# A change to a kernel

A Trainium2 kernel in raw Bass. Each change is traced through the code before it is run; then its result is given, and at the end why.

## The inputs

From the reference program:

~~~python
D_MODEL = 1024
BATCH = 1
SEQ = 1024
DEPTH = 2
GRID_W = 64
CTX_LEN = 256
MIX_WIDTH = 2 * D_MODEL
S5_WIDTH = MIX_WIDTH // 2
RG_WIDTH = MIX_WIDTH - S5_WIDTH
IN_WIDTH_EVEN = 2 * S5_WIDTH + 2 * RG_WIDTH
S5_GROUP = 16
S5_GROUPS = S5_WIDTH // S5_GROUP
S5_STATE = 64
S5_CHUNK = 128
RG_HEADS = 4
RG_HEAD_DIM = RG_WIDTH // RG_HEADS
RG_C = 8.0
CONV_W = 4
ML_WIDTH = MIX_WIDTH
IN_WIDTH_ODD = 2 * ML_WIDTH
ML_HEADS = 4
ML_HEAD_DIM = ML_WIDTH // ML_HEADS
ML_QKV_BLOCK = 4
ML_CHUNK = 64
EPS = 1e-6
kernel_name = 'hybrid_s5_rglru_mlstm_prefix_dit'
~~~

The reference program's inputs, by name, type and shape:

~~~text
x: float32 [1, 1024, 1024]
c: float32 [1, 1024]
ctx: float32 [1, 256, 1024]
c_ctx: float32 [1024]
norm_g: float32 [2, 1024]
mod_w: float32 [2, 1024, 3072]
mod_b: float32 [2, 3072]
final_g: float32 [1024]
e_w_in: float32 [1, 1024, 4096]
e_w_out: float32 [1, 2048, 1024]
s5_a_re: float32 [1, 2, 64, 64]
s5_a_im: float32 [1, 2, 64, 64]
s5_log_dt: float32 [1, 2, 64]
s5_b_re: float32 [1, 2, 64, 64, 16]
s5_b_im: float32 [1, 2, 64, 64, 16]
s5_c_re: float32 [1, 2, 64, 16, 64]
s5_c_im: float32 [1, 2, 64, 16, 64]
s5_d: float32 [1, 1024]
s5_glu_w: float32 [1, 1024, 1024]
s5_glu_b: float32 [1, 1024]
rg_conv_w: float32 [1, 4, 1024]
rg_conv_b: float32 [1, 1024]
rg_wa: float32 [1, 2, 4, 256, 256]
rg_ba: float32 [1, 2, 1024]
rg_wx: float32 [1, 2, 4, 256, 256]
rg_bx: float32 [1, 2, 1024]
rg_lam: float32 [1, 2, 1024]
o_w_in: float32 [1, 1024, 4096]
o_w_out: float32 [1, 2048, 1024]
ml_conv_w: float32 [1, 4, 2048]
ml_conv_b: float32 [1, 2048]
ml_wq: float32 [1, 512, 4, 4]
ml_wk: float32 [1, 512, 4, 4]
ml_wv: float32 [1, 512, 4, 4]
ml_w_if: float32 [1, 2, 3, 2048, 8]
ml_b_if: float32 [1, 2, 8]
ml_norm_g: float32 [1, 2048]
ml_skip: float32 [1, 2048]
~~~

## The kernel

This version passes the check below. Parts that the changes do not touch are left out, as marked.

~~~python
import math
from contextlib import ExitStack
import concourse.bass as bass
import concourse.mybir as mybir
F32 = mybir.dt.float32
F32R = mybir.dt.float32r
ALU = mybir.AluOpType
ACT = mybir.ActivationFunctionType
AX = mybir.AxisListType
P = 128
BANK = 512
D = 1024
DT = D // P
CTX, LAT = 256, 1024
TOK = CTX + LAT
# ... lines 16 to 19 left out
G, ST, HC = 64, 64, 16
T = 8
NJ = TOK // T
NJC = CTX // T
GB = 4
NB = G // GB
SL = T + 2
LAG = 2 * T - 1
PARTS = [(0, 0), (0, 1), (1, 0)]
RH, RD = 4, 256
# ... lines 30 to 59 left out
MID_SIGNALS = {"h_low": ("diag0", 1), "diag_ready": ("h_low", DT), "u_wh": ("mod0_in0", 16), "scale_row0": ("mod0_in1", 16), "u_wl": ("mod_cols", 1), "u_wd": ("sq_sum", DT - 1), "u_last": ("u_wd", 2),
    "h_back": ("mod_row", 5), "h_back2": ("par_ready", 2), "scale_row": ("scale0", 1), "sq_total": ("u_last", DT), "sq_added": ("h_back", 5), "ss_mm1": ("u_wl", DT - 2),
    "xcv_stored0": ("mod0_in2", 16), "z_stored0": ("mod0_in3", 16), "z_stored1": ("mod0_in4", 16),
    "gs_w0": ("u_w0", 64), "gs_w1": ("u_w1", 64), "glu_g0": ("rows_in", 16 * 15), "glu_g1": ("x_in", 16 * 5), "y_high": ("par_t", 3),
    "y_low": ("csig", 1), "ao_high": ("h_back2", 3), "ao_low": ("s5_nat", 1), "bo_high": ("s5_at", 1), "bo_low": ("s5_bct", 4),
    "glu_wh": ("s5_bt", 16), "glu_wl": ("s5_ct", 16), "eo_wh": ("s5_dt", 1), "eo_wl": ("s5_dar", 1), "xt_in0": ("s5_mag", 1),
    "xt_in1": ("s5_ang", 1), "gs_mm0": ("s5_sin", 1), "gs_mm1": ("lam_abs", 1), "gs_ev0": ("lam_exp", 1), "gs_ev1": ("lam_ready", 1),
    "gs_ev2": ("u_mm0", 4), "gs_stored0": ("u_mm1", 3), "gs_stored1": ("u_ev0", 4), "glu_sz1": ("u_ev1", 4),
    "y_in0": ("consts", 4), "y_in1": ("sq_ready0", DT), "y_in2": ("nt_ready0", 2 * DT), "y_in3": ("rms0", 1),
    "bo_in0": ("y_in0", 16), "bo_in1": ("y_in1", 16), "bo_in2": ("y_in2", 16), "bo_in3": ("y_in3", 16),
    "wo_in3": ("rg_dir", 4 * RH), "wo_gated": ("rg_bo", 2 * RH), "wo_high": ("rg_at", 12 * RH), "wo_low": ("rg_om", 4 * RH), "mb_in0": ("rg_sq", 4 * RH),
    "mb_in1": ("rg_sg", 2 * RH), "mb_high": ("rg_gw", 64 * RH), "mb_low": ("eg_ready", 2 * NB), "xb2_in0": ("v_ev", NB), "xb2_in1": ("v_mid", NB),
    "grow_in": ("s5_tables", 1), "fin_mm": ("pool_g", NB), "fin_sq": ("s5_in", 128), "fin_rms": ("xt_spilled", 16), "fin_y": ("xc_ready", 2 * RH),
    "bn": ("u_stored0", 64), "rs": ("u_stored1", 64),
    "mod1_row": ("scan", 4 * NJ + 1), "mod1_cols": ("scan_v", 4 * NJ + 1), "cs_wide": ("al_ready", 1),
    "gsel_zero": ("mod1_row", 2), "gsel_ready": ("bi_zero", 1), "gquad_ready": ("cs_wide", 2), "gates_spread": ("mod1_cols", 1)}
def build(nc, A, out):
    with ExitStack() as ctx:
# ... lines 78 to 85 left out
        def sem(name):
            name = lineage(name)[0]
            if name not in sems:
                sems[name] = ctx.enter_context(nc.semaphore(name))
            return sems[name]
        def past(name, n):
            return sem(name), n + lineage(name)[1]
# ... lines 93 to 96 left out
        def mm(o, lhsT, rhs, k, n):
            return nc.tensor.matmul(o, lhsT, rhs, start=(k == 0), stop=(k == n - 1))
        AR0 = -(-nc.sbuf_base // 32) * 32
        AR = sb("arena", 47520)
        ps = ctx.enter_context(nc.psum_tensor("ps", [P, 8, BANK], F32))
        psf = ps[:, :, :].rearrange("p b c -> p (b c)")
        ps3 = [psf[:, 3 * s * BANK:3 * s * BANK + TOK] for s in range(2)]
        def at(o, n):
            return AR[:, o:o + n]
        HTo, XTo, WZo, YTo, RB = 0, 10240, 10240, 20480, 30848
# ... lines 107 to 121 left out
        W0 = -(-nc.sbuf_base // 32) * 32
        W = sb("weights", 2048)
# ... lines 124 to 130 stand in the diff
        MODU = [(1, k, 1024 * h, 1024) for k in range(DT) for h in range(2)]
# ... lines 132 to 137 stand in the diff
        sq0, sq_sum0 = at(RB + 8192, 2 * TOK).rearrange("p (s t) -> p s t", s=2), at(RB + 8192 + 2 * TOK, TOK)
        rsc0, diag0 = at(RB + 15232, NBLK), at(RB + 8192, TOK).rearrange("p (b c) -> p b c", c=P)
        ntmp = [[at(RB + 8192 + (3 + q) * TOK, TOK) for q in range(2)],
                [over(f"norm_tmp{q}", TOK, AR0 + 4 * (YTo + 5152 + q * TOK), F32)[:, :] for q in range(2)]]
# ... lines 142 to 149 left out
        y_d = dram("y_chunks", [DT, P, TOK])
        v_d = dram("s5_lags", [G, HC, LAG * HC])
        g_d = dram("s5_out_maps", [NB, P, GB * 2 * SL * HC])
        gs_d = dram("glu_gates", [DT, P, TOK])
        bo_d = dram("rg_out", [DT, P, TOK])
# ... lines 155 to 186 left out
        ew_in = A["e_w_in"][0].rearrange("(k p) (m n) -> m p k n", p=P, n=P)
        glu_v = A["s5_glu_w"][0].rearrange("(k p) (m n) -> m p k n", p=P, n=P)
        ew_out = A["e_w_out"][0].rearrange("(h k p) (m n) -> h m p k n", p=P, n=P, h=2)
        def rb(o, n):
            return at(RB + o, n)
# ... lines 192 to 210 left out
        scanP = sb("s5_scan_tmp", 256)
        SH, HG = NJ // RH, G // 2
# ... lines 213 to 222 stand in the diff
        Fg = rb(0, 2560).rearrange("p (s n) -> p s n", s=2)
        Fgv = [Fg[:, s].rearrange("p (g r k h) -> p g r k h", g=GB, r=2, h=HC) for s in range(2)]
        Mb = rb(2560, 1024).rearrange("p (s g c) -> p s g c", s=2, g=GB)
# ... lines 226 to 231 left out
        IT = rb(7692, 2 * TOK).rearrange("p (s t) -> p s t", s=2)
        AT = rb(10252, 2 * TOK).rearrange("p (s t) -> p s t", s=2)
        TT = rb(12812, CV)
# ... lines 235 to 257 stand in the diff
        GWv = GW[:, :].rearrange("p (d m k n) -> p d m k n", d=2, m=2, k=2)
        K1 = 41088
# ... lines 260 to 428 left out
        def _(sp):
            def modulation_in(c):
                c0, n = MODC[c]
                sp.dma_start(modw[c], mod_v[0][:, :, c0:c0 + n]).then_inc(sem(f"mod0_in{c}"), 16)
# ... lines 433 to 438 left out
            for s in range(2):
                sp.dma_start(Wv[:, s], ew_in[s:s + 1].rearrange("m p k n -> p (m k) n")).then_inc(sem(f"u_w{s}"), 16)
            sp.wait_ge(*past("xt_ready", 24))
            sp.dma_start(xt_d, at(XTo, DT * TOK)).then_inc(sem("xt_spilled"), 16)
            for m in range(2, DT):
                sp.wait_ge(*past("u_wh", m - 1))
                sp.wait_ge(*(past("u_wd", 2) if m < 4 else past("u_wl", m - 3)))
                sp.dma_start(Wv[:, m % 2], ew_in[m:m + 1].rearrange("m p k n -> p (m k) n")).then_inc(sem(f"u_w{m % 2}"), 16)
            sp.wait_ge(*past("u_mm0", 4))
            sp.wait_ge(*past("u_last", DT))
            with nc.allow_non_contiguous_dma(reason="a thousand skip coefficients"):
                sp.dma_start(dcol, A["s5_d"][0].rearrange("(g h) -> h g", h=HC)).then_inc(sem("s5_in"), 16)
            for s in range(2):
                sp.wait_ge(*past(f"u_stored{s}", 64))
# ... lines 453 to 474 stand in the diff
            def map_rows(i, z):
                for s in range(2):
# ... lines 477 to 479 left out
                    sp.dma_start(Fu[:, s], u_b[bass.ds(GB * b, GB)].rearrange("g q j -> q g j")).then_inc(sem(f"f_in{s}"), 16)
                    for g in range(GB):
                        sp.dma_start(Mb[:, s, g], m_d[bass.ds(GB * b + g, 1)]).then_inc(sem(f"f_in{s}"), 16)
            for s in range(2):
# ... lines 484 to 490 stand in the diff
            with sp.Fori(0, NB // 4 - 1) as i:
# ... lines 492 to 508 stand in the diff
            with sp.Fori(1, DT // 2) as i:
                for s in range(2):
                    sp.wait_ge(*past("glu_wl", 2 * i + (s - 1)))
                    sp.dma_start(Wv[:, s], glu_v[bass.ds(2 * i + s, 1)].rearrange("m p k n -> p (m k) n")).then_inc(sem(f"glu_w{s}"), 16)
                    sp.wait_ge(*past("glu_ao", 2 * i + (s - 1)))
                    sp.dma_start(GS[s], gs_d[bass.ds(2 * i + s, 1)].rearrange("o p t -> p (o t)")).then_inc(sem(f"glu_g{s}"), 16)
            def mix_weights(h, i):
                for s in range(2):
                    sp.dma_start(Wv[:, s], ew_out[h, bass.ds(2 * i + s, 1)].rearrange("m p k n -> p (m k) n")).then_inc(sem(f"eo_w{s}"), 16)
# ... lines 518 to 522 left out
                sp.dma_start(XT[:, 4 * q:4 * q + 4], xt_d.rearrange("p (k t) -> p k t", k=DT)[:, 4 * q:4 * q + 4]).then_inc(sem(f"xt_in{q}"), 16)
# ... lines 524 to 530 stand in the diff
                        sp.wait_ge(*past("eo_wl", 2 * i + (DT * h + s - 1)))
                        sp.dma_start(Wv[:, s], ew_out[h, bass.ds(2 * i + s, 1)].rearrange("m p k n -> p (m k) n")).then_inc(sem(f"eo_w{s}"), 16)
            def input_weight(i, s):
                sp.wait_ge(*past(f"xz_split{s}", i))
                sp.dma_start(Wv[:, s], ow_in[bass.ds(2 * i + s, 1)].rearrange("m p k n -> p (m k) n")).then_inc(sem(f"xz_w{s}"), 16)
            sp.wait_ge(*past("eo_wl", MT))
            for s in range(2):
                sp.dma_start(Wv[:, s], ow_in[s]).then_inc(sem(f"xz_w{s}"), 16)
# ... lines 539 to 660 left out
        def _(pe):
# ... lines 662 to 727 left out
            for m in range(2, DT):
                i, s = m // 2, m % 2
                pe.wait_ge(*past("u_wl", m - 1))
# ... lines 731 to 748 left out
            with pe.Fori(0, NB // 2) as i:
                for s in range(2):
# ... lines 751 to 753 left out
                    for r in range(2):
                        for g in range(GB):
                            if r == 1 and g == GB - 1:
                                pe.wait_ge(*past(f"g_ready{s}", i + 1))
                                pe.wait_ge(*past("v_mid", b + 1))
                                pe.wait_ge(*past("v_ev", b))
# ... lines 760 to 770 left out
                    pe.wait_ge(*past(f"ub_in{s}", 16 * i + 16))
                    pe.wait_ge(*past("wz_a", b))
# ... lines 773 to 789 stand in the diff
                pe.wait_ge(*past("rg_gw", 64 * i + 64))
                pe.wait_ge(*past("xc_ready", 2 * i + 2))
                for u in range(4):
                    d, s = u // 2, u % 2
                    for m in range(2):
                        pe.wait_ge(*past(f"rg_ev{m}", 6 * i + (2 + u)))
                        for t0, n in SEGS:
# ... lines 797 to 804 stand in the diff
                    pe.wait_ge(*past(f"gs_w{z}", 16 * i + 16))
                    pe.wait_ge(*past(f"gs_ev{j}", 2 * i + z))
                    for k in range(DT):
                        last = mm(ps[:, 4 + j, 0:n], Wv[:, z, k], HT[:, k, t0:t0 + n], k, DT)
# ... lines 809 to 815 stand in the diff
                pe.wait_ge(*past(f"y_ev{s}", 2 * i + z))
                for g in range(GB):
                    o = ps[:, 2 * s + g // 2, NJ * (g % 2):NJ * (g % 2) + NJ]
                    mm(o, Mb[:, s, g], Fu[:, s, g], 0, 3)
                    for r in range(2):
                        last = mm(o, Fgv[s][:, g, r, 1:1 + T, :].rearrange("p k h -> p (k h)"), Zb[:, s, r, g], 1 + r, 3)
                last.then_inc(sem(f"f_mm{s}"), 1)
            def modulation_unit(n):
# ... lines 824 to 833 left out
                last.then_inc(sem(f"mod1_mm{n % 3}"), 1)
            def modulation_columns():
                quads = ident[:, :].rearrange("p (g c) -> p g c", g=MQ)[:, :, 0:2]
                for z, x, c, n in ((0, 0, 0, 4), (0, MN, 16, 4), (1, 0, 32, 4), (1, MN, 64, 3)):
                    for t in range(2):
                        o = ps[:, 7, c:c + 4 * n].rearrange("p (g t w) -> p g t w", t=2, w=2)[:, :, t]
# ... lines 840 to 846 stand in the diff
                        gate_rows(i + z, 1 - z, ((0, 2), (1,))[s])
                        outputs(i, z, s)
            for z in range(2):
                for s in range(2):
# ... lines 851 to 857 stand in the diff
                        last = mm(o[:, t0:t0 + w], wp[:, a, k], xs[b][:, k, t0:t0 + w], 3 * k + q, 3 * n)
# ... lines 859 to 861 left out
            for j in range(3):
                pe.wait_ge(*past(f"gs_ev{j}", DT))
            with pe.Fori(0, DT // 2) as i:
                for s in range(2):
                    pe.wait_ge(*past("glu_wl", 2 * i + (s + 1)))
                    pe.wait_ge(*past(f"glu_sz{s}", i))
# ... lines 868 to 885 left out
            def mix(h, i, s):
                xs, low = ((AOs, "ao_low"), (BOs, "bo_low"))[h]
                pe.wait_ge(*past("eo_wl", 2 * i + (DT * h + s + 1)))
                pe.wait_ge(*past(f"eo_ev{s}", 2 * i + DT * h))
                for k in range(DT):
# ... lines 891 to 900 stand in the diff
            for h in range(2):
                with pe.Fori(1 - h, DT // 2) as i:
# ... lines 903 to 1151 left out
        def _(act):
# ... lines 1153 to 1167 left out
                    nc.scalar.activation(rsc0, ps[:, 6, 0:NBLK], ACT.Sqrt, bias=cols[:, 0:1], scale=1.0 / D).then_inc(sem("rms0"), 1)
# ... lines 1169 to 1250 left out
            def state_inputs(i, s):
# ... lines 1252 to 1258 left out
                    last.then_inc(sem(("wz_a", "wz_v")[r]), 1)
                act.wait_ge(*past("v_ev", b + 1))
                act.dma_start(v_d[bass.ds(GB * b, GB)].rearrange("g h c -> h g c"),
                              Vs.rearrange("p g i h -> p g (i h)")).then_inc(sem("v_stored"), 16)
# ... lines 1263 to 1276 left out
            with act.Fori(0, RH) as i:
                act.wait_ge(*past("rg_bo", 2 * i))
                for s in range(2):
                    act.wait_ge(*past(f"rg_pmm{s}", 2 * i + 1))
                    nc.scalar.activation(xrp[:, s, 1:1 + CTX], ps3[s][:, 0:CTX], ACT.Copy)
                    nc.scalar.activation(xrp[:, s, LOFF + 1:LOFF + 1 + LAT], ps3[s][:, CTX:TOK], ACT.Copy).then_inc(sem(f"rg_ev{s}"), 1)
                act.wait_ge(*past("xc_ready", 2 * i + 2))
                for s in range(2):
                    act.wait_ge(*past(f"rg_pmm{s}", 2 * i + 2))
# ... lines 1286 to 1289 left out
                for u in range(4):
# ... lines 1291 to 1293 left out
                    for m, (dst, c0) in enumerate(((RT, C_BA), (IT, C_BX))):
                        act.wait_ge(*past(f"rg_gmm{m}", 4 * i + (u + 1)))
# ... lines 1296 to 1298 left out
                    act.wait_ge(*past("rg_ev0", 6 * i + (3 + u)))
                    nc.scalar.activation(AT[:, s], RT[:, s], ACT.Exp, scale=lamc[:, bass.ds(2 * i + (8 * d + s), 1)]).then_inc(sem("rg_at"), 1)
                    act.wait_ge(*past("rg_at", 12 * i + (3 * u + 1)))
                    if u:
                        act.wait_ge(*past("rg_om", 4 * i + u))
# ... lines 1304 to 1327 stand in the diff
            def modulation_taken(z):
# ... lines 1329 to 1335 stand in the diff
                        gate_rows(i + z, 1 - z, ((0, 2), (1,))[s])
                        outputs(i, z, s)
            modulation_taken(0)
            for z in range(2):
# ... lines 1340 to 1352 stand in the diff
            act.wait_ge(*past("bi_zero", 1))
            def mixer_weights(t):
# ... lines 1355 to 1359 left out
                    act.dma_start(WIF[t - 3][:, :, d], A["ml_w_if"][0, d, t - 3].rearrange("(t p) n -> p t n", p=P)).then_inc(sem("ml_in"), 16)
                if t == 3:
# ... lines 1362 to 1372 stand in the diff
            def glu_gates(i, s):
                t = 2 * i + s
                act.wait_ge(*past(f"glu_g{s}", 16 * i + 16))
                nc.scalar.activation(AF32[:, bass.ds(t, 1)].rearrange("p k t -> p (k t)"), GS[s], ACT.Sigmoid).then_inc(sem("glu_sg"), 1)
# ... lines 1377 to 1413 stand in the diff
                                     X2[:, bass.ds(2 * i + s, 1)].rearrange("p k t -> p (k t)"), ACT.Square).then_inc(sem("sq_ready1"), 1)
            act.wait_ge(*past("eo_mm0", 1))
            mix_weight_high(1, 0)
# ... lines 1417 to 1453 left out
            nc.scalar.activation(xmp[:, 0, LOFF + 1:LOFF + 1 + LAT], ps3[0][:, CTX:TOK], ACT.Copy).then_inc(sem("xm_ev"), 1)
            act.wait_ge(*past("xz_mm1", 1))
            nc.scalar.activation(xmp[:, 1, 1:1 + CTX], psP[1][0], ACT.Copy)
            nc.scalar.activation(xmp[:, 1, LOFF + 1:LOFF + 1 + LAT], psL[1], ACT.Copy).then_inc(sem("xm_ev"), 1)
# ... lines 1458 to 1467 left out
            def high(o, x, name, scale=1.0):
                nc.scalar.activation(o, x, ACT.Copy, scale=scale).then_inc(sem(name), 1)
# ... lines 1470 to 1624 left out
        def _(dve):
# ... lines 1626 to 1798 left out
            def state_maps(i, s):
# ... lines 1800 to 1810 left out
                V.tensor_tensor(xo(Xw[s][1]), pw(PWE[:, :, 1]), bb(BB[:, 0]), ALU.mult).then_inc(sem(f"x_ready{s}"), 1)
            def lag_matrices(i, s, n):
# ... lines 1813 to 1815 left out
                dve.wait_ge(*past("v_stored", 16 * b))
                bank = [ps[0:HC, 6 + d].rearrange("p (g k h) -> p g k h", g=GB, h=HC) for d in range(2)]
                V.tensor_copy(Vs[:, :, 0:T], bank[1])
                V.tensor_copy(Vs[:, :, T:LAG], bank[0][:, :, 1:T])
                V.tensor_tensor(vtmp, bank[1][:, :, T - 1], Dg[:, gs], ALU.add).then_inc(sem("dve_chain"), 1)
# ... lines 1821 to 1826 stand in the diff
                V.tensor_tensor(HT[:, k], HTs[0][:, k].bitcast(F32), HLOW[:, k].bitcast(F32), ALU.add).then_inc(sem("h_back"), 1)
# ... lines 1828 to 1841 left out
            dve.wait_ge(*past("e_mm0", NB // 2))
            dve.wait_ge(*past("e_mm1", NB // 2))
            dve.wait_ge(*past("wz_a", NB))
            dve.wait_ge(*past("wz_v", NB))
            dve.wait_ge(*past("lam_ready", 1))
            V.memset(WZ[:, 0, :, HG:G], 0.0).then_inc(sem("scan_v"), 1)
# ... lines 1848 to 1850 left out
            with dve.Fori(0, RH) as i:
# ... lines 1852 to 1868 left out
                dve.wait_ge(*past("rg_bo", 2 * i))
# ... lines 1870 to 1898 left out
                def recurrence(u):
                    d, s = u // 2, u % 2
                    dve.wait_ge(*past("rg_sq", 4 * i + (u + 1)))
                    if u == 0:
                        dve.wait_ge(*past("bo_stored", 16 * i))
                    ilink(V.tensor_tensor(IT[:, s], IT[:, s], RT[:, s], ALU.mult))
                    if d == 0:
                        V.tensor_tensor_scan(HH[:, s], AT[:, s], IT[:, s], 0.0, ALU.mult, ALU.add).then_inc(sem("rg_dir"), 1)
                    else:
# ... lines 1908 to 1911 left out
                        V.tensor_tensor(HH[:, s], HH[:, s], RT[:, s], ALU.add).then_inc(sem("rg_dir"), 1)
                        dve.wait_ge(*past("rg_dir", 4 * i + (3 + s)))
                        V.tensor_tensor(HH[:, s], HH[:, s], SG[:, s], ALU.mult).then_inc(sem("rg_bo"), 1)
# ... lines 1915 to 1919 left out
            dve.wait_ge(*past("rg_bo", 2 * RH))
            dve.wait_ge(*past("scan", 4 * NJ + 1))
            dve.wait_ge(*past("scan_v", 4 * NJ + 1))
            with dve.Fori(0, NB // 2) as i:
                for s in range(2):
# ... lines 1925 to 1930 left out
                    V.tensor_copy(Zb[bk, s, :, :, NJC:NJ][:, :, :, ::-1], take(bk, slice(NJC, NJ))).then_inc(sem(f"z_ready{s}"), 1)
            def low(o, x, h, name):
                V.tensor_tensor(o, x, h.bitcast(F32), ALU.subtract).then_inc(sem(name), 1)
            def weight_low(kind, s, t):
                dve.wait_ge(*past(f"{kind}_wh", t + 1))
                low(WPs[s][:, 1], Wv[:, s], WPs[s][:, 0], f"{kind}_wl")
            def glu_mixed(i, s):
                t = 2 * i + s
                dve.wait_ge(*past("glu_sg", t + 1))
                ao = AF32[:, bass.ds(t, 1)]
                V.tensor_tensor(GS[s], GS[s], ao.rearrange("p k t -> p (k t)"), ALU.mult).then_inc(sem("glu_ev"), 1)
                dve.wait_ge(*past(f"glu_sz{s}", i + 1))
                V.tensor_tensor(SZ, SZ, YF32[:, bass.ds(t, 1)].rearrange("p k t -> p (k t)"), ALU.mult).then_inc(sem("glu_ev"), 1)
# ... lines 1944 to 1965 stand in the diff
                if h == 0:
# ... lines 1967 to 1978 left out
            def folded(t, z, n):
                dve.wait_ge(*past("fold_mm", t + 1))
                dve.wait_ge(*past(f"cq_stored{z}", 16 * n))
                V.tensor_copy(cqs[:, z], ps[:, 7, P:2 * P])
# ... lines 1983 to 1989 stand in the diff
            folded(0, 0, 0)
            weight_low("eo", 1, 3)
            with dve.Fori(1, DT // 2 - 1) as i:
# ... lines 1993 to 2125 left out
            def low(o, x, h, name):
                V.tensor_tensor(o, x, h.bitcast(F32), ALU.subtract).then_inc(sem(name), 1)
# ... lines 2128 to 2180 left out
            def head(i, last_head):
                k_ = [0]
                first = isinstance(i, int) and i == 0
# ... lines 2184 to 2318 left out
        def _(pool):
# ... lines 2320 to 2326 left out
            for m in range(2, DT):
                pool.wait_ge(*past("u_wh", m + 1))
                GP.tensor_tensor(wu[m][:, 1], Wv[:, m % 2], wu[m][:, 0].bitcast(F32), ALU.subtract).then_inc(sem("u_wl"), 1)
            for k in (1, 3, 5):
                pool.wait_ge(*past("u_last", k + 1))
                GP.tensor_tensor(HT[:, k], HTs[0][:, k].bitcast(F32), HLOW[:, k].bitcast(F32), ALU.add).then_inc(sem("h_back2"), 1)
# ... lines 2333 to 2353 left out
            pool.wait_ge(*past("wz_a", NB))
            pool.wait_ge(*past("wz_v", NB))
# ... lines 2356 to 2359 left out
            with pool.Fori(0, NJ) as i:
# ... lines 2361 to 2365 left out
                pool.wait_ge(*past("scan", 4 * i + 3))
                GP.tensor_tensor(s1, s1, s2, ALU.add).then_inc(sem("scan"), 1)
# ... lines 2368 to 2387 stand in the diff
            GP.memset(bmask, 1.0).then_inc(sem("bm"), 1)
# ... lines 2389 to 2425 left out
            def input_weight(i, s):
# ... lines 2427 to 2429 left out
                GP.tensor_tensor(WXs[s][:, 0], Wv[:, s], ones[:, :].unsqueeze(1).to_broadcast([P, DT, P]), ALU.mult).then_inc(sem("w_high"), 1)
# ... lines 2431 to 2530 left out
def kernel(**inputs):
# ... lines 2532 to 2536 left out
    arrays, A = {}, {}
    for name, a in inputs.items():
        a = np.ascontiguousarray(a)
        arrays[f"in_{name}"] = a
        A[name] = nc.dram_tensor(f"in_{name}", a.shape, _mybir.dt.from_np(a.dtype), kind="ExternalInput").ap()
# ... lines 2542 to 2544 left out
~~~

## The check

Each version is built for the chip and then run in the instruction-level simulator with its race detector on. The run must end, and the outputs must be finite and agree with the reference within bounds. A version can fail by a data race, a semaphore race, a deadlock, NaN or inf, wrong values, a read of memory that it has not written, or a refusal by the build. The simulator fills memory that was never written with NaN and refuses most reads of bytes that still belong to an earlier tile. The race detector takes semaphore waits and drains, with what follows from them, as order. Queue order serves between TensorE's matmuls and transposes, except in the row-tile case below; on another engine it does not order a compute instruction's write after an earlier compute instruction's read, whatever the distance. It also counts as data races, when nothing orders them, two engines on one PSUM bank and 32-partition quadrant, reads included; two matmuls from different row tiles of one tiling mode into one bank and quadrant; and two Pool instructions in which different Q7 cores both read or both write the same 16 partitions, the cores being counted from each operand's start partition. A wait on an engine's compute instruction covers its earlier compute instructions. Most reads of SBUF or PSUM bytes last written under another tensor's name are refused, padding included.

## Change 1, to the kernel above

~~~diff
--- before.py
+++ after.py
@@ -124,7 +124,7 @@
         Wv = W[:, :].rearrange("p (s k n) -> p s k n", s=2, k=DT)
         GW0 = -(-nc.sbuf_base // 32) * 32
         GW = sb("weights2", 2048)
-        modw1 = [GW[:, 0:1024], GW[:, 1024:2048], at(42112, 1024)]
+        modw1 = [at(o, 1024) for o in (44928, 45952, 42112)]
         mod1_rows = [at(43136 + 512 * z, 512) for z in range(2)]
         csw = at(44160, DT * 32).rearrange("p (k c) -> p k c", k=DT)
         MQ, MN = 4, 256
@@ -132,6 +132,7 @@
         for k in range(DT):
             MODU += [(1, k, 2048, 1024), (0, k, 2304, 768)]
         MU1 = 2 * DT
+        MODN = [2] * (NB // 2) + [3] * 5 + [1, 0, 0]
         def over(name, n, offset, dtype=F32R):
             return nc.alloc_sbuf_tensor_at(name, [P, n], dtype, offset=offset)
         squares = at(XTo, DT * TOK).rearrange("p (s t) -> p s t", s=DT)
@@ -213,10 +214,10 @@
         SPs = [[scanP[:, 128 * h + 64 * v:128 * h + 64 * v + 64].rearrange("p (r g) -> p r g", r=2) for v in range(2)] for h in range(2)]
         nat = rb(14336, 1280).rearrange("p (v q) -> p v q", q=64)
         Eg = rb(15616, 1024).rearrange("p (r g c) -> p r g c", r=2, g=GB)
-        Ub = GW[:, 0:1280].rearrange("p (s g j) -> p s g j", s=2, g=GB)
-        Vs = W[0:HC, 0:GB * LAG * HC].rearrange("p (g i h) -> p g i h", g=GB, h=HC)
-        Dg = W[0:HC, 960:960 + G * HC].rearrange("p (g h) -> p g h", h=HC)
-        dcol = W[0:HC, 1984:1984 + G]
+        Ub = [W[:, o:o + 640].rearrange("p (g j) -> p g j", g=GB) for o in (0, 1408)]
+        Vs = GW[0:HC, 0:GB * LAG * HC].rearrange("p (g i h) -> p g i h", g=GB, h=HC)
+        Dg = GW[0:HC, 960:960 + G * HC].rearrange("p (g h) -> p g h", h=HC)
+        dcol = GW[0:HC, 1984:1984 + G]
         u_b = u_d.rearrange("k (g h) (s j) -> (k g) (h s) j", h=HC, s=T)
         y_b = y_d.rearrange("k (g h) (t j) -> (k g) t h j", h=HC, t=T)
         u_stage = at(XTo, 2 * TOK).rearrange("p (z s j) -> p z s j", z=2, s=T)
@@ -235,23 +236,24 @@
         HH = rb(14095, 2 * TOK).rearrange("p (s t) -> p s t", s=2)
         SG = rb(0, 2 * TOK).rearrange("p (s t) -> p s t", s=2)
         lt = scanP[:, 0:96].rearrange("p (v c) -> p v c", v=6)
-        BBs = GW[:, 1280:1536]
+        BBs = W[:, 640:896]
         BBv = BBs.rearrange("p (s r h g) -> p s r h g", s=2, r=2, h=HC)
         sa = at(XTo + 4608, 384).rearrange("p (v r g) -> p v r g", v=3, r=2)
         tB = at(XTo + 2560, 2048).rearrange("p (r h g) -> p r h g", r=2, h=HC)
         pg1 = rb(3840, 640)
         nident = rb(11264, P)
-        Xw = [[rb(4480, 512), GW[:, 1536:2048]], [rb(4992, 512), rb(3328, 512)]]
+        Xw = [[rb(4480, 512), W[:, 896:1408]], [rb(4992, 512), rb(3328, 512)]]
         AO = rb(0, DT * TOK).rearrange("p (k t) -> p k t", k=DT)
         YT = at(YTo, DT * TOK).rearrange("p (k t) -> p k t", k=DT)
+        gst0 = GW[:, 0:TOK]
         gst = rb(8704, 2 * TOK).rearrange("p (s t) -> p s t", s=2)
         SZ, *GS = [over(f"glu_tmp{q}", TOK, AR0 + 4 * (RB + 10240 + q * TOK), F32)[:, :] for q in range(3)]
         def parts(name, offsets):
             return [over(f"{name}_part{q}", DT * TOK, AR0 + 4 * o)[:, :].rearrange("p (k t) -> p k t", k=DT) for q, o in enumerate(offsets)]
-        YTs = parts("y", (HTo, XTo))
+        YTs = parts("y", (XTo, YTo))
         AOs = parts("ao", (HTo, RB))
         BOs = parts("bo", (HTo, YTo))
-        YF32, AF32 = [over(f"{n}_full", DT * TOK, AR0 + 4 * o, F32)[:, :].rearrange("p (k t) -> p k t", k=DT) for n, o in (("y", YTo), ("ao", RB))]
+        YF32, AF32, BF32 = [over(f"{n}_full", DT * TOK, AR0 + 4 * o, F32)[:, :].rearrange("p (k t) -> p k t", k=DT) for n, o in (("y", HTo), ("ao", RB), ("bo", YTo))]
         WPs = [over(f"out_weight_parts{z}", 2048, o)[:, :].rearrange("p (q k n) -> p q k n", q=2, k=DT) for z, o in enumerate((GW0, AR0 + 4 * 44928))]
         m_d = bass.AP(v_d.tensor, 0, [[HC * LAG * HC, G], [LAG * HC, HC], [HC, T], [1, P]])
         vtmp = rb(11392, GB * HC)[0:HC].rearrange("p (g h) -> p g h", g=GB)
@@ -453,22 +455,27 @@
             with sp.Fori(0, NB // 2) as i:
                 for s in range(2):
                     sp.wait_ge(*past(f"e_mm{s}", i))
-                    sp.dma_start(Ub[:, s], u_b[bass.ds(GB * (2 * i + s), GB)].rearrange("g q j -> q g j")).then_inc(sem(f"ub_in{s}"), 16)
-            sp.wait_ge(*past("v_stored", 16 * NB))
-            sp.wait_ge(*past("e_mm0", NB // 2))
-            sp.wait_ge(*past("e_mm1", NB // 2))
-            with sp.Fori(0, RH) as i:
-                for s in range(2):
-                    sp.wait_ge(*past(f"rg_pmm{s}", 2 * i))
-                    sp.dma_start(Wv[:, s], ew_in[bass.ds(2 * i + 16 + s, 1)].rearrange("m p k n -> p (m k) n")).then_inc(sem(f"rg_w{s}"), 16)
+                    sp.dma_start(Ub[s], u_b[bass.ds(GB * (2 * i + s), GB)].rearrange("g q j -> q g j")).then_inc(sem(f"ub_in{s}"), 16)
+            def branch_out(i):
+                sp.wait_ge(*past("rg_bo", 2 * i + 2))
+                sp.dma_start(bo_d[2 * i:2 * i + 2].rearrange("s p t -> p s t"), HH).then_inc(sem("bo_stored"), 16)
+            sp.wait_ge(*past("v_mm1", NB // 2))
+            for i in range(RH):
+                for s in range(2):
+                    sp.wait_ge(*(past(f"rg_pmm{s}", 2 * i) if i else past(f"e_mm{s}", NB // 2)))
+                    sp.dma_start(Wv[:, s], ew_in[2 * i + 16 + s:2 * i + 17 + s].rearrange("m p k n -> p (m k) n")).then_inc(sem(f"rg_w{s}"), 16)
+                if i:
+                    branch_out(i - 1)
+                else:
+                    sp.wait_ge(*past("v_stored", 16 * NB))
                 for s in range(2):
                     sp.wait_ge(*past(f"rg_gmm{s}", 4 * i))
                 for d in range(2):
                     for m, name in enumerate(("rg_wa", "rg_wx")):
-                        sp.dma_start(GWv[:, d, m], A[name][0, d, bass.ds(i, 1)].rearrange("o (k p) n -> p (o k) n", p=P)).then_inc(sem("rg_gw"), 16)
+                        sp.dma_start(GWv[:, d, m], A[name][0, d, i:i + 1].rearrange("o (k p) n -> p (o k) n", p=P)).then_inc(sem("rg_gw"), 16)
                 for s in range(2):
                     sp.wait_ge(*past(f"rg_pmm{s}", 2 * i + 1))
-                    sp.dma_start(Wv[:, s], ew_in[bass.ds(2 * i + 24 + s, 1)].rearrange("m p k n -> p (m k) n")).then_inc(sem(f"rg_w{s}"), 16)
+                    sp.dma_start(Wv[:, s], ew_in[2 * i + 24 + s:2 * i + 25 + s].rearrange("m p k n -> p (m k) n")).then_inc(sem(f"rg_w{s}"), 16)
             def gate_weight(i, z):
                 sp.wait_ge(*past(f"gs_mm{z}", 3 * i))
                 sp.dma_start(Wv[:, z], ew_in[bass.ds(2 * i + 8 + z, 1)].rearrange("m p k n -> p (m k) n")).then_inc(sem(f"gs_w{z}"), 16)
@@ -484,7 +491,7 @@
                 sp.wait_ge(*past(f"rg_pmm{s}", 2 * RH))
             for z in range(2):
                 gate_weight(0, z)
-            sp.wait_ge(*past("rg_bo", 2 * RH))
+            branch_out(RH - 1)
             sp.wait_ge(*past("g_stored0", 16 * NB // 2))
             sp.wait_ge(*past("g_stored1", 16 * NB // 2))
             map_rows(0, 0)
@@ -492,17 +499,20 @@
                 for z in range(2):
                     gate_weight(i + 1, z)
                     map_rows(i + z, 1 - z)
+            def glu_weight(s):
+                sp.wait_ge(*past(f"gs_mm{s}", 12))
+                sp.dma_start(Wv[:, s], glu_v[s]).then_inc(sem(f"glu_w{s}"), 16)
+            glu_weight(0)
             map_rows(NB // 4 - 1, 1)
-            for z in range(2):
-                sp.wait_ge(*past(f"gs_mm{z}", 12))
-            for s in range(2):
-                sp.wait_ge(*past(f"z_ready{s}", NB // 2))
+            sp.wait_ge(*past("gs_mm1", 12))
+            for q, (k0, n) in enumerate(((0, 2), (2, 2), (4, 2), (6, 1), (7, 1))):
+                for s in range(2):
+                    sp.wait_ge(*past(f"y_stored{s}", 16 * GB * (k0 + n)))
+                sp.dma_start(YF32[:, k0:k0 + n], y_d[k0:k0 + n].rearrange("k p t -> p k t")).then_inc(sem(f"y_in{q}"), 16)
+                if q == 0:
+                    glu_weight(1)
+            for s in range(2):
                 sp.wait_ge(*past(f"gs_stored{s}", 64))
-                sp.dma_start(Wv[:, s], glu_v[s]).then_inc(sem(f"glu_w{s}"), 16)
-            for q in range(4):
-                for s in range(2):
-                    sp.wait_ge(*past(f"y_stored{s}", 16 * GB * 2 * (q + 1)))
-                sp.dma_start(YF32[:, 2 * q:2 * q + 2], y_d[2 * q:2 * q + 2].rearrange("k p t -> p k t")).then_inc(sem(f"y_in{q}"), 16)
             sp.wait_ge(*past("mod1_cols", 1))
             for s in range(2):
                 sp.dma_start(GS[s], gs_d[s]).then_inc(sem(f"glu_g{s}"), 16)
@@ -524,7 +534,7 @@
             sp.wait_ge(*past("glu_ao", DT))
             sp.wait_ge(*past("bo_stored", 16 * RH))
             for q in range(4):
-                sp.dma_start(YF32[:, 2 * q:2 * q + 2], bo_d[2 * q:2 * q + 2].rearrange("k p t -> p k t")).then_inc(sem(f"bo_in{q}"), 16)
+                sp.dma_start(BF32[:, 2 * q:2 * q + 2], bo_d[2 * q:2 * q + 2].rearrange("k p t -> p k t")).then_inc(sem(f"bo_in{q}"), 16)
             for h in range(2):
                 with sp.Fori(1 - h, DT // 2) as i:
                     for s in range(2):
@@ -773,17 +783,20 @@
                     pe.wait_ge(*past("wz_v", b))
                     for r in range(2):
                         for g in range(GB):
-                            last = mm(ps[:, 2 + 2 * r + g // 2, NJ * (g % 2):NJ * (g % 2) + NJ], Eg[:, r, g], Ub[:, s, g], 0, 1)
+                            last = mm(ps[:, 2 + 2 * r + g // 2, NJ * (g % 2):NJ * (g % 2) + NJ], Eg[:, r, g], Ub[s][:, g], 0, 1)
                     last.then_inc(sem(f"e_mm{s}"), 1)
-            pe.wait_ge(*past("wz_a", NB))
-            pe.wait_ge(*past("wz_v", NB))
-            pe.wait_ge(*past("v_ev", NB))
-            with pe.Fori(0, RH) as i:
+            pe.wait_ge(*past("h_back", 5))
+            pe.wait_ge(*past("h_back2", 3))
+            def branch_head(i):
                 for kind in range(2):
                     for s in range(2):
                         pe.wait_ge(*past(f"rg_w{s}", 32 * i + 16 * kind + 16))
                         pe.wait_ge(*past(f"rg_ev{s}", 6 * i + kind))
                         for t0, n in SEGS:
+                            if isinstance(i, int) and kind == 0 and s == 0 and t0 == 1024:
+                                pe.wait_ge(*past("wz_a", NB))
+                                pe.wait_ge(*past("wz_v", NB))
+                                pe.wait_ge(*past("v_ev", NB))
                             for k in range(DT):
                                 last = mm(ps3[s][:, t0:t0 + n], Wv[:, s, k], HT[:, k, t0:t0 + n], k, DT)
                         last.then_inc(sem(f"rg_pmm{s}"), 1)
@@ -797,8 +810,9 @@
                             for k in range(2):
                                 last = mm(ps3[m][:, t0:t0 + n], GWv[:, d, m, k, P * s:P * s + P], xcb[:, k, t0:t0 + n], k, 2)
                         last.then_inc(sem(f"rg_gmm{m}"), 1)
-            pe.wait_ge(*past("rg_ev0", 6 * RH))
-            pe.wait_ge(*past("rg_ev1", 6 * RH))
+            branch_head(0)
+            with pe.Fori(1, RH) as i:
+                branch_head(i)
             def gate_rows(i, z, js):
                 for j in js:
                     t0, n = SEGS[j]
@@ -809,7 +823,7 @@
                     last.then_inc(sem(f"gs_mm{z}"), 1)
             def outputs(i, z, s):
                 b = 4 * i + 2 * z + s
-                for n in (2 * b, 2 * b + 1):
+                for n in range(sum(MODN[:b]), sum(MODN[:b + 1])):
                     modulation_unit(n)
                 pe.wait_ge(*past(f"f_in{s}", 192 * i + (96 * z + 96)))
                 pe.wait_ge(*past(f"z_ready{s}", 2 * i + (z + 1)))
@@ -840,7 +854,10 @@
                         pe.wait_ge(*past("mod1_row", 2))
                         last = mm(o, mod1_rows[z][:, x + P * t:x + P * t + P], quads[:, 0:n], 0, 1)
                 last.then_inc(sem("mod1_cols"), 1)
-            gate_rows(0, 0, (0, 2, 1))
+            gate_rows(0, 0, (2,))
+            pe.wait_ge(*past("rg_ev0", 6 * RH))
+            pe.wait_ge(*past("rg_ev1", 6 * RH))
+            gate_rows(0, 0, (0, 1))
             for i in range(NB // 4 - 1):
                 for z in range(2):
                     for s in range(2):
@@ -851,7 +868,8 @@
                     if z == 0:
                         gate_rows(NB // 4 - 1, 1, ((0, 2), (1,))[s])
                     outputs(NB // 4 - 1, z, s)
-            modulation_columns()
+                    if z and not s:
+                        modulation_columns()
             def three_parts(o, wp, xs, k, n):
                 for q, (a, b) in enumerate(PARTS):
                     for t0, w in SEGS:
@@ -891,10 +909,10 @@
                     pe.wait_ge(*past(low, k + 1))
                     last = three_parts(ps3[s], WPs[s], xs, k, DT)
                 last.then_inc(sem(f"eo_mm{s}"), 1)
-            for s in range(2):
-                pe.wait_ge(*past(f"glu_sz{s}", 4))
+            pe.wait_ge(*past("glu_sz0", 4))
             mix(0, 0, 0)
             fold_transposes(0)
+            pe.wait_ge(*past("glu_sz1", 4))
             mix(0, 0, 1)
             pe.wait_ge(*past("eo_ev0", 2))
             fold_sums(0)
@@ -1304,24 +1322,26 @@
                     nc.scalar.activation(TT[:, 0:TOK], AT[:, s], ACT.Square).then_inc(sem("rg_at"), 1)
                     nc.scalar.activation(RT[:, s], RT[:, s], ACT.Tanh, scale=lamc[:, bass.ds(2 * i + (16 + 8 * d + s), 1)]).then_inc(sem("rg_at"), 1)
                 root(3)
-                act.wait_ge(*past("rg_bo", 2 * i + 2))
-                act.dma_start(bo_d[bass.ds(2 * i, 2)].rearrange("s p t -> p s t"), HH).then_inc(sem("bo_stored"), 16)
             def gate_rows(i, z, js):
                 if 0 in js:
                     act.wait_ge(*past(f"gs_stored{z}", 16 * i))
+                first = isinstance(i, int) and i == 0 and z == 0
+                o = gst0 if first else gst[:, z]
                 for j in js:
                     t0, n = SEGS[j]
-                    act.wait_ge(*past(f"gs_mm{z}", 3 * i + ((0, 2, 1).index(j) + 1)))
-                    nc.scalar.activation(gst[:, z, t0:t0 + n], ps[:, 4 + j, 0:n], ACT.Copy).then_inc(sem(f"gs_ev{j}"), 1)
+                    act.wait_ge(*past(f"gs_mm{z}", 3 * i + ((2, 0, 1) if first else (0, 2, 1)).index(j) + 1))
+                    nc.scalar.activation(o[:, t0:t0 + n], ps[:, 4 + j, 0:n], ACT.Copy).then_inc(sem(f"gs_ev{j}"), 1)
                 if 1 in js:
                     for j in range(3):
                         act.wait_ge(*past(f"gs_ev{j}", 2 * i + (z + 1)))
-                    act.dma_start(gs_d[bass.ds(2 * i + z, 1)].rearrange("o p t -> p (o t)"), gst[:, z]).then_inc(sem(f"gs_stored{z}"), 16)
-            def outputs(i, z, s):
+                    act.dma_start(gs_d[bass.ds(2 * i + z, 1)].rearrange("o p t -> p (o t)"), o).then_inc(sem(f"gs_stored{z}"), 16)
+            def outputs(i, z, s, then=None):
                 act.wait_ge(*past(f"f_mm{s}", 2 * i + (z + 1)))
                 act.wait_ge(*past(f"y_stored{s}", 2 * 16 * GB * i + 16 * GB * z))
                 nc.scalar.activation(Yb[:, s].rearrange("p (a b) j -> p a (b j)", a=2),
                                      ps[:, 2 * s:2 * s + 2, 0:2 * NJ], ACT.Gelu_apprx_tanh).then_inc(sem(f"y_ev{s}"), 1)
+                if then:
+                    then()
                 act.wait_ge(*past(f"y_ev{s}", 2 * i + (z + 1)))
                 for g in range(GB):
                     act.dma_start(y_b[bass.ds(GB * (4 * i + 2 * z + s) + g, 1)].rearrange("o t h j -> (o t) h j"), Yb[:, s, g]).then_inc(sem(f"y_stored{s}"), 16)
@@ -1329,7 +1349,8 @@
                 for q in range(3):
                     act.wait_ge(*past(f"mod1_mm{q}", (MU1 * (z + 1) - q + 2) // 3))
                 nc.scalar.activation(mod1_rows[z], ps[:, 7], ACT.Copy).then_inc(sem("mod1_row"), 1)
-            gate_rows(0, 0, (0, 2, 1))
+            gate_rows(0, 0, (2, 0, 1))
+            act.wait_ge(*past("rg_bo", 2 * RH))
             with act.Fori(0, 2) as i:
                 for z in range(2):
                     for s in range(2):
@@ -1340,13 +1361,32 @@
                 for s in range(2):
                     gate_rows(2 + z, 1 - z, ((0, 2), (1,))[s])
                     outputs(2, z, s)
-            for z in range(2):
-                for s in range(2):
-                    if z == 0:
-                        gate_rows(NB // 4 - 1, 1, ((0, 2), (1,))[s])
-                    if z and s:
-                        modulation_taken(1)
-                    outputs(NB // 4 - 1, z, s)
+            def high(o, x, name):
+                nc.scalar.activation(o, x, ACT.Copy).then_inc(sem(name), 1)
+            def glu_weight_high(i, s):
+                act.wait_ge(*past(f"glu_w{s}", 16 * i + 16))
+                high(WPs[s][:, 0], Wv[:, s], "glu_wh")
+            def outputs_high(k):
+                act.wait_ge(*past(f"y_in{k // 2 if k < DT - 1 else 4}", 16))
+                high(YTs[0][:, k], YF32[:, k], "y_high")
+            for s in range(2):
+                gate_rows(NB // 4 - 1, 1, ((0, 2), (1,))[s])
+                if s:
+                    modulation_taken(1)
+                outputs(NB // 4 - 1, 0, s)
+            act.wait_ge(*past("gs_stored0", 16))
+            glu_weight_high(0, 0)
+            for s in range(2):
+                act.wait_ge(*past(f"z_ready{s}", NB // 2))
+            outputs(NB // 4 - 1, 1, 0, lambda: outputs_high(0))
+            outputs_high(1)
+            outputs(NB // 4 - 1, 1, 1)
+            outputs_high(2)
+            for z in range(3):
+                act.wait_ge(*past(f"mod1_mm{z}", (11, 11, 10)[z]))
+            glu_weight_high(0, 1)
+            for k in range(3, DT):
+                outputs_high(k)
             act.wait_ge(*past("bo_stored", 16 * RH))
             act.wait_ge(*past("scan", 4 * NJ + 1))
             act.wait_ge(*past("scan_v", 4 * NJ + 1))
@@ -1362,11 +1402,6 @@
                     for d in range(2):
                         for n in range(2):
                             act.dma_start(BI[64 * n + 32 * d:64 * n + 32 * d + MH, :], A["ml_b_if"][0, d, MH * n:MH * n + MH].rearrange("(h o) -> h o", o=1)).then_inc(sem("ml_in"), 16)
-            def high(o, x, name):
-                nc.scalar.activation(o, x, ACT.Copy).then_inc(sem(name), 1)
-            def glu_weight_high(i, s):
-                act.wait_ge(*past(f"glu_w{s}", 16 * i + 16))
-                high(WPs[s][:, 0], Wv[:, s], "glu_wh")
             def mix_weight_high(i, s):
                 act.wait_ge(*past(f"eo_w{s}", 16 * i + 16))
                 high(WPs[s][:, 0], Wv[:, s], "eo_wh")
@@ -1377,37 +1412,31 @@
                 act.wait_ge(*past(f"glu_mm{s}", i + 1))
                 act.wait_ge(*past("glu_ao", t))
                 nc.scalar.activation(SZ, ps3[s], ACT.Sigmoid, bias=PV[:, bass.ds(t + C_GLUB, 1)]).then_inc(sem(f"glu_sz{s}"), 1)
-            for z in range(2):
-                act.wait_ge(*past(f"gs_mm{z}", 12))
-            for k in range(DT):
-                act.wait_ge(*past(f"y_in{k // 2}", 16))
-                high(YTs[0][:, k], YF32[:, k], "y_high")
-                if k == 0:
-                    for z in range(2):
-                        act.wait_ge(*past(f"mod1_mm{z}", 11))
-                    glu_weight_high(0, 0)
             for s in range(2):
                 act.wait_ge(*past(f"gs_stored{s}", 64))
                 act.wait_ge(*past(f"y_stored{s}", 16 * GB * (NB // 2)))
-            act.wait_ge(*past("mod1_mm2", 10))
-            glu_weight_high(0, 1)
             for i in range(DT // 2 - 1):
                 for s in range(2):
                     glu_gates(i, s)
                     glu_weight_high(i + 1, s)
                     mixer_weights(2 * i + s)
-            for s in range(2):
-                glu_gates(DT // 2 - 1, s)
-                mix_weight_high(0, s)
-            for k in range(DT):
+            def mixed_high(k):
                 act.wait_ge(*past("glu_ao", k + 1))
                 high(AOs[0][:, k], AF32[:, k], "ao_high")
+            glu_gates(DT // 2 - 1, 0)
+            mix_weight_high(0, 0)
+            for k in range(DT - 2):
+                mixed_high(k)
+            glu_gates(DT // 2 - 1, 1)
+            mix_weight_high(0, 1)
+            for k in (DT - 2, DT - 1):
+                mixed_high(k)
             def transposed(u):
                 act.wait_ge(*past("bd_t", u + 1))
                 nc.scalar.activation(BDT.rearrange("p m c -> p (m c)"), ps[:, 6, 0:3 * P], ACT.Copy).then_inc(sem("bdt_ready"), 1)
             def bo_high(k):
                 act.wait_ge(*past(f"bo_in{k // 2}", 16))
-                high(BOs[0][:, k], YF32[:, k], "bo_high")
+                high(BOs[0][:, k], BF32[:, k], "bo_high")
             def square_mixed(i, s):
                 act.wait_ge(*past(f"eo_ev{s}", 2 * i + (DT + 2)))
                 nc.scalar.activation(squares[:, bass.ds(2 * i + s, 1)].rearrange("p k t -> p (k t)"),
@@ -1821,6 +1850,7 @@
                 chained(n)
                 V.tensor_tensor(Vs[:, :, T - 1], bank[0][:, :, 0], vtmp, ALU.add).then_inc(sem("v_ev"), 1)
             dve.wait_ge(*past("u_mm0", 4))
+            dve.wait_ge(*past("u_wl", DT - 2))
             state_maps(0, 0)
             for k in (0, 2, 4, 6, 7):
                 dve.wait_ge(*past("u_last", k + 1))
@@ -1944,22 +1974,27 @@
                 dve.wait_ge(*past("glu_ev", 4 * i + (2 * s + 2)))
                 V.tensor_tensor(ao.rearrange("p k (j t) -> p (k j) t", t=T), SZ.rearrange("p (t j) -> p j t", t=T),
                                 GS[s].rearrange("p (j t) -> p j t", t=T), ALU.mult).then_inc(sem("glu_ao"), 1)
+            weight_low("glu", 0, 0)
             for k in range(DT):
                 dve.wait_ge(*past("y_high", k + 1))
                 low(YTs[1][:, k], YF32[:, k], YTs[0][:, k], "y_low")
-                if k == 0:
-                    weight_low("glu", 0, 0)
-            weight_low("glu", 1, 1)
+                if k == 2:
+                    weight_low("glu", 1, 1)
             with dve.Fori(0, DT // 2 - 1) as i:
                 for s in range(2):
                     glu_mixed(i, s)
                     weight_low("glu", s, 2 * i + (s + 2))
-            for s in range(2):
-                glu_mixed(DT // 2 - 1, s)
-                weight_low("eo", s, s)
-            for k in range(DT):
+            def mixed_low(k):
                 dve.wait_ge(*past("ao_high", k + 1))
                 low(AOs[1][:, k], AF32[:, k], AOs[0][:, k], "ao_low")
+            glu_mixed(DT // 2 - 1, 0)
+            weight_low("eo", 0, 0)
+            for k in range(DT - 2):
+                mixed_low(k)
+            glu_mixed(DT // 2 - 1, 1)
+            mixed_low(DT - 2)
+            weight_low("eo", 1, 1)
+            mixed_low(DT - 1)
             modulation(1)
             def mixed_in(h, i, s):
                 dve.wait_ge(*past(f"eo_mm{s}", i + (DT // 2 * h + 1)))
@@ -1983,7 +2018,7 @@
                 V.tensor_copy(WFc[:, bass.ds(t, 1)].rearrange("p t w n -> p (t w n)"), ps[:, 7, 0:32]).then_inc(sem("fold_ev"), 1)
             def bo_low(k):
                 dve.wait_ge(*past("bo_high", k + 1))
-                low(BOs[1][:, k], YF32[:, k], BOs[0][:, k], "bo_low")
+                low(BOs[1][:, k], BF32[:, k], BOs[0][:, k], "bo_low")
             mixed_in(0, 0, 0)
             weight_low("eo", 0, 2)
             mixed_in(0, 0, 1)
@@ -2368,20 +2403,18 @@
                 pool.wait_ge(*past("scan", 4 * i + 4))
                 GP.tensor_tensor(w, w, s1, ALU.add).then_inc(sem("scan"), 1)
             GP.memset(BI[:, :], 0.0).then_inc(sem("bi_zero"), 1)
-            for m in range(2):
-                pool.wait_ge(*past(f"rg_gmm{m}", 4 * RH))
             def modulation_in(n):
                 l, k, c0, w = MODU[n]
                 if n >= 3:
                     pool.wait_ge(*past(f"mod1_mm{n % 3}", n // 3))
                 pool.dma_start(modw1[n % 3][:, 0:w], mod_k[l][k][:, c0:c0 + w]).then_inc(sem(f"mod1_in{n % 3}"), 16)
-            modulation_in(0)
-            modulation_in(1)
             pool.wait_ge(*past("rg_bo", 2 * RH))
-            modulation_in(2)
             GP.memset(at(44160, DT * 32), 0.0).then_inc(sem("cs_wide"), 1)
             pool.wait_ge(*past("cs_wide", 1))
             GP.tensor_copy(csw[:, :, 0:2], csv).then_inc(sem("cs_wide"), 1)
+            pool.wait_ge(*past("bo_stored", 16 * RH))
+            for n in range(3):
+                modulation_in(n)
             for n in range(3, len(MODU)):
                 modulation_in(n)
             pool.wait_ge(*past("glu_ao", DT))
~~~

### Trace

1. Hunks in order.
- `modw1` slots 0 and 1 move from GW to arena 44928 and 45952. `MODN` is new.
- `Ub`, `BBs` and `Xw[0][1]` go to W. `Vs`, `Dg` and `dcol` go to GW. `gst0` is GW 0:1280.
- `YTs` sit at XTo/YTo, `YF32` at HTo, and the new `BF32` at YTo.
- SP: the branch loop is unrolled and takes over the `bo_d` store. The glu weights load earlier, and `y_in` has five pieces with a new `y_in4`.
- PE: early branch head, first gate row order (2,0,1), `MODN` schedule, earlier columns, split `glu_sz` waits.
- ACT and DVE: y parts start between outputs, the last glu step is split, and a `u_wl` wait is added.
- Pool: the `rg_gmm` wait goes and a `bo_stored` wait comes.

2. `modw1` space. 44928 is RB+14080, so slots 0 and 1 cover RB 14080..16128. `HH` is RB 14095..16655. Could a modulation load hit HH while it is being stored? Pool waits `bo_stored` 16*RH = 64 before `modulation_in(0)`, and that store reads HH after `rg_bo` 8. Slot 2 (RB 11264) lies in AT and follows the same wait. `WPs[1]` shares 44928..46976, and `glu_weight_high(0, 1)` comes after `mod1_mm` 11, 11, 10. The 32 units give n%3 counts of 11, 11, 10. Closed.

3. `MODN` is eight 2s, five 3s, then 1, 0, 0: 16 entries, sum 32. After b=7, 16 units are done, which suits `modulation_taken(0)` with MU1=16. Units 16..30 fall in b=8..12 and unit 31 in b=13. ACT calls `modulation_taken(1)` before the b=13 output. PE issues unit 31 ahead of its b=13 outputs, and the ACT wait is on `mod1_mm` alone, so no cycle forms. Columns after b=14 wait for `mod1_row` 2, which ACT gives before b=13's GELU.

4. W in the state phase. `state_maps(0, 0)` writes W 896..1408 while input weights m=6 and 7 could still be read. The added `u_wl` DT-2 = 6 is Pool's m=7 subtraction, itself behind `u_wh` 8, so ACT, Pool and the DMA are past. `dcol` goes to GW: SP waits `u_mm0` 4 and `u_last` DT. DVE and Pool also take `u_last` as leave to rewrite the chunks that the last input pass reads, so PE is past its final pass. `Ub` loads come after the `u_stored` waits.

5. Back to weights. `rg_w0` overwrites W 0..1024 (Ub[0], BBs, part of Xw) after `v_mm1` 8 and `e_mm0` 8. `rg_w1` overwrites Ub[1] and the rest of Xw after `e_mm1` 8. The increment of `v_mm1` is in left-out PE lines. The gate weights enter GW after `v_stored` 256, which orders the Vs and Dg reads. That covers the removed wait.

6. Early `branch_head(0)`. ps3[0] is banks 0 to 2, and the e matmuls use banks 2 to 5. With s=0, banks 0 and 1 are written before the `wz_a`, `wz_v`, `v_ev` waits, and bank 2 (t0 == 1024) after them. The s=1 matmuls follow in PE order. HT must be whole: `h_back` 5 and `h_back2` 3 match chunks 0,2,4,6,7 and 1,3,5. Other users of banks 0 and 1 are in left-out lines; the Eg evacuation must precede the last e matmuls as their data.

7. Branch loop on SP at i=1: load rg_w (`rg_pmm` 2), then `rg_bo` 2, then store HH. DVE at i=1 waits `bo_stored` 16 before u=0 writes HH. `rg_bo` 2 needs only iteration 0's gates, already issued on PE. At i=3 the pattern is the same, and `branch_out(3)` brings 64. ACT keeps its `rg_bo` 2*i wait at the top. No cycle.

8. First gate row. PE order is 2, then `rg_ev` 24 on both, then 0 and 1. ACT's index in (2,0,1) gives 1, 2, 3. Bank 6 is outside ps3. `gst0` overwrites gate weights: `gs_mm0` 1 lies after every `rg_gmm` on PE, whose matmuls complete in order by the Trainium skill's page "TensorE: Matmul & The Clock Gate". Later rows use `gst` at RB 8704, after ACT's `rg_bo` 8. With Fori i the `first` test is false, and the index falls back to (0,2,1).

9. `WPs[0]` over GW: `glu_weight_high(0, 0)` waits `gs_stored0` 16, the gst0 store. DVE's half (1024..2048) waits `glu_wh` 1, which carries that order. SP's glu weight 0 waits `gs_mm0` 12.

10. Y pieces. Chunk k holds blocks 2k and 2k+1, so both `y_stored` counts must be 64*(k+1), and the code waits 64*(k0+n): 128, 256, 384, 448, 512. Chunk 6 reads `y_in3` and chunk 7 `y_in4`, which match. HTo is free after `gs_mm0` and `gs_mm1` 12. XTo holds WZ: ACT waits both `z_ready` 8 before its first high part. YTo previously took YF32 loads at this stage.

11. Does ACT hang in `outputs(3, 1, 0, ...)`? It waits `y_in0`, which needs blocks 0..3 stored and SP past `map_rows(3, 1)`. That needs the slots of blocks 12 and 13, done on PE without ACT's later work. `outputs_high(2)` needs `y_in1`, behind `glu_weight(1)` with `gs_mm1` 12. DVE's `weight_low("glu", 1, 1)` after k=2 needs `glu_wh` 2, issued by ACT right after high part 2. It runs on.

12. PE's glu matmuls use bank 2 while ACT may still read block 15 from banks 2 and 3. Formerly `y_high` came after all outputs; now y_high 1 does not. The lines between `three_parts` and the `gs_ev` waits are left out, so this cannot be settled from print. Chunk 7 at the latest is behind `y_stored`, but the first matmul is not. It remains a risk.

13. Final split. `mixed_high(k)` writes HTo chunk k after `glu_ao` k+1, and DVE's YF32[k] read precedes that increment. ACT does t=6, high 0..5, t=7, high 6 and 7. DVE does t=6, low 0..5, t=7, low 6, weight, low 7. Each need (`glu_ao` up to 6, then `glu_sg` 8, then `ao_high` 7) is issued first. PE's mix(0,0,0) needs only ps3[0] (`glu_sz0` 4), and `glu_sz1` 4 comes before ps3[1]. BF32 loads follow `glu_ao` 8, when PE has finished with YTs[1].

14. GS loads cover RB 11520..14080, over `mod1_rows` and csw. `mod1_cols` and `gs_stored` 64 precede them. `y_in4` has no lineage entry and needs one more semaphore; the total is not printed.

15. Weighing: the printed moves each have a matching wait. The riskiest new access is the early y part work against PSUM banks 2 and 3, resting on unprinted PE waits; next is `gst0` over GW, closed by `gs_mm0` and `gs_stored0`. A pass is the forecast, with a data race the likeliest alternative.

Verdict before the run: it passes the check (chance of passing: 72 in 100).

### Result

The version passed the check.

## Why change 1 passed

A near version failed with a semaphore race:

~~~text
SemaphoreRace: SP (I-541) increments semaphore 146:rms0 from 17 to 33 and is not ordered after Activation (I-10465)'s wait for it >= 17, which can be met by SP (I-538) (incremented it to 17) and also by this update: on hardware the wait may pass after either.
~~~

From that version to this one:

~~~diff
--- before.py
+++ after.py
@@ -67,5 +67,5 @@
     "gs_ev2": ("u_mm0", 4), "gs_stored0": ("u_mm1", 3), "gs_stored1": ("u_ev0", 4), "glu_sz1": ("u_ev1", 4),
     "y_in0": ("consts", 4), "y_in1": ("sq_ready0", DT), "y_in2": ("nt_ready0", 2 * DT), "y_in3": ("rms0", 1),
-    "bo_in0": ("y_in0", 16), "bo_in1": ("y_in1", 16), "bo_in2": ("y_in2", 16), "bo_in3": ("y_in3", 32),
+    "bo_in0": ("y_in0", 16), "bo_in1": ("y_in1", 16), "bo_in2": ("y_in2", 16), "bo_in3": ("y_in3", 16),
     "wo_in3": ("rg_dir", 4 * RH), "wo_gated": ("rg_bo", 2 * RH), "wo_high": ("rg_at", 12 * RH), "wo_low": ("rg_om", 4 * RH), "mb_in0": ("rg_sq", 4 * RH),
     "mb_in1": ("rg_sg", 2 * RH), "mb_high": ("rg_gw", 64 * RH), "mb_low": ("eg_ready", 2 * NB), "xb2_in0": ("v_ev", NB), "xb2_in1": ("v_mid", NB),
@@ -509,5 +509,5 @@
                 for s in range(2):
                     sp.wait_ge(*past(f"y_stored{s}", 16 * GB * (k0 + n)))
-                sp.dma_start(YF32[:, k0:k0 + n], y_d[k0:k0 + n].rearrange("k p t -> p k t")).then_inc(sem(f"y_in{min(q, 3)}"), 16)
+                sp.dma_start(YF32[:, k0:k0 + n], y_d[k0:k0 + n].rearrange("k p t -> p k t")).then_inc(sem(f"y_in{q}"), 16)
                 if q == 0:
                     glu_weight(1)
@@ -1368,5 +1368,5 @@
                 high(WPs[s][:, 0], Wv[:, s], "glu_wh")
             def outputs_high(k):
-                act.wait_ge(*past(f"y_in{min(k // 2, 3)}", 32 if k == DT - 1 else 16))
+                act.wait_ge(*past(f"y_in{k // 2 if k < DT - 1 else 4}", 16))
                 high(YTs[0][:, k], YF32[:, k], "y_high")
             for s in range(2):
~~~

Chunks 6 and 7 now arrive by two DMAs. The easiest break was to let both count on one semaphore.

`.then_inc(sem(f"y_in{q}"), 16)` gives piece 4 its own `y_in4`. ACT waits `f"y_in{k // 2 if k < DT - 1 else 4}"` at 16, so only one DMA can meet each wait. `y_in3` reuses `rms0` after its one earlier increment, so chunk 6 waits for 17.

The near version used `y_in{min(q, 3)}`. Both loads raised `rms0`, 1 to 17 and 17 to 33, and chunk 6 waited for 17. The message names exactly this: SP (I-538) makes 17, SP (I-541) makes 33, and Activation (I-10465)'s wait may pass after either.

Between the two loads SP waited only for `y_stored`, whose stores ACT issues before its chunk 6 wait, so nothing put the second load after that wait, nor after the first load's completion. The deciding rule is the message's. The Trainium skill's page "DMA: Bandwidth & Descriptors" says the same of silicon: two in-flight DMAs on one semaphore can fill each other's count, so chunk 6 could be read before it landed. That harm on a chip was not run.

`bo_in3` returns to an offset of 16, because `y_in3` now ends after one increment.

The trace in hindsight. The forecast was right. Step 10 decided it: "Chunk 6 reads `y_in3` and chunk 7 `y_in4`, which match". It matched the names and recounted the `y_stored` waits as 128, 256, 384, 448 and 512, but did not ask what sharing would do. Step 14 noted the new semaphore only as a space question.



Step 12 (bank 2 against block 15's read) rested on left-out PE lines. So did parts of step 5 (the `v_mm1` increment) and step 6 (other users of banks 0 and 1). The pass settles these doubts for the simulator's detector, and also the semaphore total in step 14.

To carry over. When a load is split into more DMAs than it has semaphores, check that every increment a wait does not count is ordered after that wait or after the increments it counts, and that any later signal reusing that semaphore starts from its new final count.
